# A change to a kernel

A Trainium2 kernel in raw Bass. Each change is traced through the code before it is run; then its result is given, and at the end why.

## The inputs

From the reference program:

~~~python
D_MODEL = 1024
BATCH = 1
SEQ = 1024
DEPTH = 1
D_MIX = D_MODEL
D_RWKV = D_MIX // 2
D_CONV = D_MIX - D_RWKV
HEAD_DIM = 64
N_RWKV_HEADS = D_RWKV // HEAD_DIM
N_CONV_GROUPS = D_CONV // HEAD_DIM
W_LORA = 32
A_LORA = 32
V_LORA = 32
G_LORA = 96
CONV_WIDTH = 31
FFN_CONV_WIDTH = 3
D_FF = 2816
GLU_COLS = 2 * D_CONV
RWKV_COLS = 3 * D_RWKV + W_LORA + A_LORA + G_LORA
COLS_FIRST = GLU_COLS + RWKV_COLS
COLS_REST = COLS_FIRST + V_LORA
RMS_EPS = 1e-6
LN_EPS = 1e-5
GN_EPS = 64e-5
CHUNK = 64
N_META = 16
PAD = CHUNK - N_META
A_KDIM = 128
A_HEADS = D_MODEL // A_KDIM
A_FDIM = A_HEADS * A_KDIM
A_WIDTH = D_MODEL // 2
A_VDIM = A_WIDTH // A_HEADS
POOL_WINDOWS = (2, 4, 8, 16)
B_GROUPS = 4
B_WIDTH = D_MODEL // 2
B_GDIM = B_WIDTH // B_GROUPS
N_BRANCH = 2
SPLITS = (A_FDIM, 2 * A_FDIM, 2 * A_FDIM + A_WIDTH, 2 * A_FDIM + 2 * A_WIDTH,
          2 * A_FDIM + 2 * A_WIDTH + B_WIDTH, 2 * A_FDIM + 2 * A_WIDTH + B_WIDTH + D_MODEL)
CONV_W = 3
EPS = 1e-6
def setup_inputs(seed=0):
    out = dict(first_inputs(seed))
    for name, value in second_inputs(seed + 1).items():
        if name != "x":
            out[name + "_2"] = value
    return out
def setup_inputs(seed=0):
    import zlib
    import numpy as np
    out = dict(_drawn_inputs(seed))
    spreads = {}
    factors = {'decay_up': 3.453,
     'lnx_b': 8.0,
     'cconv_b': 4.359,
     'cln_b': 8.0,
     'ffn_conv_b': 6.46,
     'meta_tokens_2': 4.113,
     'lb_logits_2': 3.359,
     'norm1_g_2': 2.817,
     'b_f_2': 8.0,
     'head_norm_g_2': 5.998,
     'conv_b_2': 64.0,
     'pool_scale_2': 2.812,
     'norm2_g_2': 8.0}
    for name, (base, spread) in spreads.items():
        noise = np.random.default_rng([zlib.crc32(name.encode()), seed]).standard_normal(out[name].shape)
        drawn = base * np.exp(spread * noise) if base else spread * noise
        out[name] = __import__('jax').numpy.asarray(drawn.astype(out[name].dtype))
    for name, factor in factors.items():
        out[name] = (out[name] * factor).astype(out[name].dtype)
    return out
~~~

## The kernel

This version passes the check below. Parts that the changes do not touch are left out, as marked.

~~~python
import itertools
from collections import namedtuple
from contextlib import ExitStack
import concourse.bass as bass
from concourse import mybir
import numpy as np
ALU = mybir.AluOpType
ACT = mybir.ActivationFunctionType
AX = mybir.AxisListType
F32 = mybir.dt.float32
F32R = mybir.dt.float32r
P = 128
T = 1024
D = 1024
# ... lines 15 to 24 left out
H = 8
# ... lines 26 to 50 left out
PIECES, FIRST, ROWS = param_rows()
# ... lines 52 to 76 left out
    return np.ascontiguousarray(np.concatenate(list(out.values()), axis=1).astype(np.float32)), first
CONSTS, CONST_AT = shape_constants()
class Made:
# ... lines 80 to 87 stand in the diff
        eng.wait_ge(self.sem, (j + 1) * self.turn + self.next)
        eng.sem_inc(self.sem, n)
        self.next = (self.next + n) % self.turn
    def by(self, instruction, name):
        assert self.names[self.next] == name, (self.names[self.next], name)
        self.next = (self.next + 1) % self.turn
        instruction.then_inc(self.sem, 1)
    def wait(self, eng, j, name, back=0):
        names = self.before if back else self.names
        eng.wait_ge(self.sem, (j + 1 - back) * self.turn + names.index(name) + 1)
# ... lines 98 to 111 left out
class Scope:
    used = []
    def __init__(self, nc, tag, side="left", at=None):
        self.nc, self.tag, self.side, self.at, self.ctx = nc, tag, side, at, ExitStack()
# ... lines 116 to 119 left out
    def sb(self, name, shape, dt=F32):
        if self.at is None:
            return self.ctx.enter_context(self.nc.sbuf_tensor(f"{self.tag}_{name}", shape, dt, side=self.side))
# ... lines 123 to 125 left out
    def ps(self, name, shape, dt=F32):
        return self.ctx.enter_context(self.nc.psum_tensor(f"{self.tag}_{name}", shape, dt))
# ... lines 128 to 175 left out
def first_norm(nc, ins, consts, table, ident, turned, x_src, gain, hi, lo, col_mu, col_landed, following):
    with Scope(nc, "norm1", at=TOKENS1) as s:
# ... lines 178 to 220 left out
        def scalar(act):
            def statistics(i):
# ... lines 223 to 225 left out
                nc.scalar.activation(stds[:, i:i + 1], sums[:, i:i + 1], ACT.Sqrt, scale=1.0 / D,
                                     bias=eps[:]).then_inc(std_ready, 1)
# ... lines 228 to 242 left out
        def vector(dve):
# ... lines 244 to 249 left out
            def split(i):
                dve.wait_ge(hi_ready, i + 1)
                nc.vector.tensor_tensor(lo[:, :, columns(i)], turned[i % 2][:], hi[:, :, columns(i)].bitcast(F32),
                                        ALU.subtract).then_inc(lo_ready, 1)
# ... lines 254 to 270 left out
        def tensor(pe):
            def turn(i):
# ... lines 273 to 295 left out
class Stream:
    def __init__(self, s, projected, spare):
        self.raw = s.sb("w_raw", [P, KD, P])
# ... lines 299 to 301 left out
        self.landed = [s.sem(f"w_landed{e}") for e in range(2)]
# ... lines 303 to 309 left out
    def load(self, sp, n, slot, src, first=False):
# ... lines 311 to 315 left out
    def split_hi(self, nc, act, n, turn, slot, m=P, first=False):
        act.wait_ge(self.landed[slot], 16 * (turn + 1))
        if not first:
            act.wait_ge(self.product_ready, n - 1)
        nc.scalar.activation(self.hi[:, slot, :, 0:m], self.raw_of(n, m), ACT.Copy).then_inc(
            self.hi_ready, 1)
    def split_lo(self, eng, tensor_tensor, n, slot, m=P):
        eng.wait_ge(self.hi_ready, n + 1)
        tensor_tensor(self.lo[:, slot, :, 0:m], self.raw_of(n, m),
                                self.hi[:, slot, :, 0:m], ALU.subtract).then_inc(self.lo_ready, 1)
# ... lines 326 to 333 left out
def first_projections(nc, ins, table, col_mu, col_landed, hi, lo, c, rkv, low, conv, projected, quarter0):
# ... lines 335 to 337 left out
    order = [("low", 0, 64), ("low", 1, 96)] + [("rkv", n, P) for n in (4, 5, 6, 7, 0, 1, 2, 3, 8, 9, 10, 11)]
    steps = GLU + len(order)
    between = [15, 14, 14, 6] + [6, 6, 7, 6, 6, 5, 6, 7, 6, 0, 6, 6, 5, 0]
    with Scope(nc, "proj1", at=WEIGHTS1) as s:
# ... lines 342 to 391 left out
        def scalar(act):
# ... lines 393 to 395 left out
            def shift(n):
# ... lines 397 to 403 left out
                nc.scalar.activation(shifted[0:m, 1:1 + T], flat[n % 2][0:m, :], ACT.Copy,
                                     scale=mu).then_inc(shifted_ready, 1)
            def seed(f):
                act.wait_ge(st.psum_free, 2 * f + 2)
                column, bias = FIRST["cconv_w"] + f, FIRST["cconv_b"] + f
                nc.scalar.activation(conv[:, f, :], c[:, f, 0:T], ACT.Identity, scale=table[:, column:column + 1],
                                     bias=table[:, bias:bias + 1]).then_inc(projected.seeded, 1)
# ... lines 411 to 426 left out
        def vector(dve):
            def split_lo(n):
                st.split_lo(dve, nc.vector.tensor_tensor, n, n % 2, rows(n))
            def shift(n):
                kind, j, m = order[n - GLU]
                dst = rkv[:, j, :] if kind == "rkv" else low[0:m, j, :]
                column = j if kind == "rkv" else 12 + j
# ... lines 434 to 442 left out
            taps = first_taps(nc, dve, table, c, conv, projected)
# ... lines 444 to 466 left out
def first_taps(nc, dve, table, c, conv, projected):
    todo = iter([(f, t) for f in range(4) for t in range(min(f, 1), CONVW)])
    def taps(n):
        for f, t in itertools.islice(todo, n):
            column = FIRST["cconv_w"] + 4 * t + f
            if t == 0:
                bias = FIRST["cconv_b"] + f
# ... lines 474 to 482 left out
RAWS = 3
EARLY = 4
# ... lines 485 to 503 left out
    order = [(n, 0) for n in ADMIT] + [("lba0", 0), ("lba1", 0)]
# ... lines 505 to 519 left out
def early_wout_buffers(nc, w, hi, lo, rkv, conv):
    def at(offset, name, dt=F32R):
        return Scope(nc, "wout1", at=offset).sb(name, [P, D], dt)
    raw = [at(offset, f"raw{e}", F32) for e, offset in enumerate(WOUT1_SLOTS[2 * EARLY:])]
# ... lines 524 to 528 left out
def recurrence1(nc, ins, consts, table, ident, rkv, low, c, conv, projected, wout):
    place = quarter_pieces()
    CONSTS_LANDED = 16 * 8
    with Scope(nc, "rec1") as s:
# ... lines 533 to 551 left out
        slots = [WEIGHTS1 + n * KD * P * 4 for n in range(7)]
        lba, xt, lm1, xx, lm0, kk, tt = (at(slots[n]).sb(name, shape) for n, (name, shape) in enumerate((
# ... lines 554 to 580 left out
        consts_landed, ups_landed, run_landed, expand_landed, made, low_ready = (
# ... lines 582 to 1566 left out
def project_and_norm(nc, tag, w, hi, lo, x, ident, gain, x_src, following, post_gain=None, x_dst=None,
# ... lines 1568 to 1571 left out
    order = WOUT1_ORDER if early else list(range(KD))
    done = EARLY if early else 0
    with Scope(nc, tag, at=WOUT1_REST if early else STAGE) as s:
        if mixed:
# ... lines 1576 to 1578 left out
            raw = [raws.sb(f"raw{e}", [P, D]) for e in range(RAWS)]
            normed = Scope(nc, tag, at=WOUT2_NORMED).sb("normed", [P, 2, D])
            s.at = WOUT2_REST
        else:
            w_hi, w_lo = ([t[order.index(k)][:] for k in range(KD)] for t in (early.w_hi, early.w_lo))
            raw = early.raw
# ... lines 1585 to 1669 left out
        def gpsimd(pool):
            for n in range(done, KD):
# ... lines 1672 to 1677 left out
                nc.gpsimd.tensor_tensor(w_lo[k], raw[n % RAWS][:], w_hi[k], ALU.subtract).then_inc(w_lo_ready, 1)
# ... lines 1679 to 1688 left out
        def tensor(pe):
# ... lines 1690 to 1697 left out
            def turn(i):
# ... lines 1699 to 1748 left out
        def scalar(act):
            def statistics(i, src, scratch, col, sums_sem, std_sem):
# ... lines 1751 to 1754 left out
                nc.scalar.activation(std[0:m, col:col + 1], sums[0:m, col:col + 1], ACT.Sqrt, scale=1.0 / D,
                                     bias=eps[0:m, :]).then_inc(std_sem, 1)
# ... lines 1757 to 1787 left out
        def vector(dve):
# ... lines 1789 to 1794 left out
            def split(i):
                dve.wait_ge(hi_ready, i + 1)
                vec.tensor_tensor(lo[:, :, columns(i)], turned_of(i)[:, :, 0:rows(i)], hi[:, :, columns(i)].bitcast(F32),
                                  ALU.subtract).then_inc(lo_ready, 1)
# ... lines 1799 to 1801 left out
            if early:
                for n, k in enumerate(order[done:]):
                    dve.wait_ge(src_hi_ready, n + 1)
                    vec.tensor_tensor(lo[:, k, :], early.sources[k], hi[:, k, :].bitcast(F32), ALU.subtract).then_inc(
# ... lines 1806 to 1849 left out
def feed_forward(nc, tag, ins, table, ident, hi, lo, f, second, post_gain, out_dst, x_src=None, gain=None, meta_src=None,
# ... lines 1851 to 1853 left out
    taps, bias = (FIRST["conv_w_2"], FIRST["conv_b_2"]) if second else (FIRST["ffn_conv_w"], FIRST["ffn_conv_b"])
    wide = F1 // P if second else 2 * F1 // P
    groups = F1 // P
    c0 = META if second else 0
    ctx = 2 if second else 0
    func = ACT.Silu if second else ACT.Gelu_apprx_tanh
    half = KD // 2
    DOWN = [f"down{t}" for t in range(2 * NT)]
# ... lines 1862 to 1874 stand in the diff
        low = Scope(nc, tag, at=LOW)
        r03 = slot.sb("r03", [P, 2, half, P])
        w03 = [slot.sb(f"w03{n}", [P, 2, half, P], F32R) for n in ("h", "l")]
# ... lines 1878 to 1880 left out
        S1 = low.sb("S1", [P, half, P])[:]
        low_at = (LOW, S1_at)
        assert low.at <= FEATURES and slot.at <= MIXED
# ... lines 1884 to 1886 left out
        hid_hi, hid_lo = (s.sb(n, [P, 2, T], F32R) for n in ("hid_hi", "hid_lo"))
        y = s.sb("y", [P, 3 * SPAN] if second else [P, 2, T])
        ug, uu = s.sb("ug", [P, ctx + T]), s.sb("uu", [P, T])
# ... lines 1890 to 1892 left out
        R11, R12, R21, R22 = r03[:, 0], r03[:, 1], r12[:, 0], r12[:, 1]
        slots = [(w03[0][:, 0], w03[1][:, 0]), (w12[0][:, 0], w12[1][:, 0]), (w12[0][:, 1], w12[1][:, 1]),
                 (w03[0][:, 1], w03[1][:, 1])]
        y0 = y[:, 0:T] if second else y[:, 0, :]
        staged = uu[:] if second else y[:, 1, :]
# ... lines 1898 to 1903 left out
        d_raw, xbuf = room[:, 0:2, last_half], room[:, 2, last_half]
# ... lines 1905 to 1908 left out
        bank_b, bank_c = out[1][:, 0, :], out[0][:, 2 if second else 1, :]
# ... lines 1910 to 1945 left out
        landed = {n: s.sem(f"landed{n}") for n in ("11", "12", "21", "22")}
        d_landed, last_landed, cleared, first_hi_ready = (
            s.sem(n) for n in ("d_landed", "last_landed", "cleared", "first_hi_ready"))
        act_first = act_names[0:7] + ["hi_P1", "hi_P2", "hi_P6", "hi_P5"] + [n for n in act_names[7:] if n[:2] != "hi"]
        pool_first = pool_names[0:4] + ["lo_P1", "S1", "S3", "S2", "lo_P2", "lo_P6", "lo_P5", "S4"]
        A = Made(s.sem("scalar_made"), act_names)
        V = Made(s.sem("vector_made"), dve_names)
        M = Made(s.sem("tensor_made"), pe_names)
        G = Made(s.sem("pool_made"), pool_names)
# ... lines 1955 to 1965 left out
        else:
            drained, stored, x_ready, lo_ready = join.drained, join.stored, join.x_ready, join.lo_ready
            meta_landed, gains_landed, sums_ready, std_ready, inv_ready = (
                s.sem(n) for n in ("meta_landed", "gains_landed", "sums_ready", "std_ready", "inv_ready"))
            normed_ready, turned_ready, hi_ready = (s.sem(n) for n in ("normed_ready", "turned_ready", "hi_ready"))
            xs_landed = [s.sem(f"xs_landed{e}") for e in range(2)]
        LAST = groups - 1
        ALONE = groups - 4
        def turns(eng, turn):
            for made, first_names, names in ((A, act_first, act_names), (G, pool_first, pool_names),
                                             (M, pe_names, pe_names), (V, dve_names, dve_names)):
                made.order(first_names)
                made.order(names)
# ... lines 1979 to 1989 stand in the diff
        def new_columns(n):
            return slice(META + (n - 1) * P, META + n * P) if n else slice(0, META)
        def new_rows(n):
            return P if n else META
        def load_block(sp, g, name):
            c, k0, dst = {"11": (0, 0, R11), "12": (0, 512, R12), "21": (F1, 0, R21), "22": (F1, 512, R22)}[name]
            sp.dma_start(dst, up[k0:k0 + 512, bass.ds(g * P + c, P)].rearrange("(k p) m -> p k m", p=P)).then_inc(
                landed[name], 16)
# ... lines 1998 to 2007 left out
        def sync(sp):
            def turn(g, par, has_down, first=False, last=False):
# ... lines 2010 to 2013 left out
                if has_down:
                    G.wait(sp, j, "dlo")
                    sp.sem_inc(cleared, 1)
                    load_down(sp, g)
                if not last:
# ... lines 2019 to 2032 stand in the diff
            load_block(sp, 1, "11")
            load_block(sp, 1, "12")
            sp.wait_ge(plain_lo, 2)
            load_block(sp, 1, "21")
            load_block(sp, 1, "22")
            G.order(pool_first)
            G.wait(sp, 0, "S4")
# ... lines 2040 to 2049 stand in the diff
            sp.wait_ge(last_lo_ready, 2)
            load_last(sp, LAST)
            M.wait(sp, j, "P4")
# ... lines 2053 to 2071 left out
        def plain_split_lo(pool, n):
# ... lines 2073 to 2076 left out
            w, raw = plain_operands(n)
            nc.gpsimd.tensor_tensor(w[1][:], raw[:], w[0][:], ALU.subtract).then_inc(plain_lo, 1)
# ... lines 2079 to 2098 left out
        def t_split_lo(eng, tensor_tensor, t, name, sem):
            eng.wait_ge(t_hi_ready, HI_ORDER.index((t, name)) + 1)
            tensor_tensor(t_part(t, name, 1), t_raw_of(t, name), t_part(t, name, 0).bitcast(F32), ALU.subtract).then_inc(
# ... lines 2102 to 2135 left out
        def gpsimd(pool):
            tt = nc.gpsimd.tensor_tensor
            def split_lo(j, name, slot_, raw, back=0):
                A.wait(pool, j, f"hi_{name}")
                G.by(tt(slots[slot_][1], raw, slots[slot_][0], ALU.subtract), f"lo_{name}")
            def next_group(g, j):
                split_lo(j, "P2", 3, R12)
                pool.wait_ge(landed["21"], (g + 2) * 16)
                pool.wait_ge(landed["22"], (g + 2) * 16)
                G.by(tt(S1, R21, R22, ALU.add), "S1")
                pool.wait_ge(landed["11"], (g + 2) * 16)
                G.wait(pool, j, "S1")
                G.by(tt(R21, R11, R21, ALU.subtract), "S3")
                split_lo(j, "P1", 0, R11)
                G.wait(pool, j, "lo_P1")
# ... lines 2151 to 2168 stand in the diff
            plain_split_lo(pool, 1)
            for t, name in POOL_LO[4:7]:
                t_split_lo(pool, tt, t, name, t_pool_lo)
            pool.wait_ge(t_pool_lo, 7)
            G.order(pool_first)
            G.start(pool)
            G.skip(pool, 0, 4)
            split_lo(0, "P1", 0, R11)
            for block in ("21", "22", "11"):
                pool.wait_ge(landed[block], 2 * 16)
            G.by(tt(S1, R21, R22, ALU.add), "S1")
            G.wait(pool, 0, "S1")
            G.by(tt(R21, R11, R21, ALU.subtract), "S3")
            G.by(tt(R11, S1, R11, ALU.subtract), "S2")
            split_lo(0, "P2", 3, R12)
            t_split_lo(pool, tt, 5, "T4", t_pool_lo)
            split_lo(0, "P6", 1, R11)
            split_lo(0, "P5", 2, S1)
            G.wait(pool, 0, "lo_P2")
            G.by(tt(R12, R12, R11, ALU.subtract), "S4")
            turns(pool, turn)
            for n in range(4):
                pool.wait_ge(last_hi_ready, n + 1)
                if n % 2:
                    tt(last_w[n][:, 1, :], r12_flat, last_w[n][:, 0, :], ALU.subtract).then_inc(last_lo_ready, 1)
                else:
                    tt(last_w[n][:, 1, :].rearrange("p (a b) -> p a b", a=2), d_raw,
                       last_w[n][:, 0, :].rearrange("p (a b) -> p a b", a=2), ALU.subtract).then_inc(last_lo_ready, 1)
# ... lines 2197 to 2226 left out
        def tensor(pe):
# ... lines 2228 to 2236 left out
            def gate_product(slot_, k0, fresh):
                if not second:
                    return block_product(slot_, b21 if k0 else b11, [bank_a], fresh)
                return block_product(slot_, (hi, lo), [out[0][:, 0, 0:258], out[0][:, 1, 0:256]], fresh,
# ... lines 2241 to 2243 left out
            def down_tile(par, t):
                i, h = t // 2, t % 2
                for part, (a, b) in enumerate(((hid_hi, d_hi), (hid_lo, d_hi), (hid_hi, d_lo))):
                    mm = nc.tensor.matmul(accs[t % len(accs)], a[:, par, i * P:(i + 1) * P], b[:, h, :],
                                          start=part == 0, stop=part == 2)
                return mm
            def turn(g, par, has_down, first=False, last=False):
# ... lines 2251 to 2257 stand in the diff
                        if first:
                            pe.wait_ge(plain_hid_lo, 1)
                        else:
                            V.wait(pe, j, "hid_lo")
                    for t in range(4 * chunk, 4 * chunk + 4):
                        if t >= len(accs):
                            V.wait(pe, j, f"down{t - len(accs)}")
                        elif t == 0:
                            V.wait(pe, j, DOWN[-1], back=1)
                        M.by(down_tile(1 - par, t), f"down{t}")
                G.wait(pe, j, "lo_P1", back=1)
                A.wait(pe, j, "c11", back=1)
# ... lines 2270 to 2272 left out
                G.wait(pe, j, "lo_P6", back=1)
                V.wait(pe, j, "c21", back=1)
# ... lines 2275 to 2278 left out
                G.wait(pe, j, "lo_P5", back=1)
                V.wait(pe, j, "c12", back=1)
                if first:
                    wait_block(pe, "T1")
                M.by(block_product(2, block_t(T1), [bank_c], True), "P5")
                G.wait(pe, j, "lo_P2", back=1)
                A.wait(pe, j, "x")
                M.by(gate_product(3, half, False), "P2")
                downs(0)
                G.wait(pe, j, "lo_P7")
                V.wait(pe, j, "u2")
                if first:
# ... lines 2291 to 2306 stand in the diff
                        a_hi, a_lo = (hid_hi[:, k], hid_lo[:, k]) if k < 2 else (hid20[k - 2][:, 0], hid20[k - 2][:, 1])
                        w = last_w[k]
                        for part, (a, b) in enumerate(((a_hi, w[:, 0]), (a_lo, w[:, 0]), (a_hi, w[:, 1]))):
# ... lines 2310 to 2327 left out
            M.start(pe)
            dense(pe, 3).then_inc(plain_up, 1)
            pe.wait_ge(plain_lo, 2)
            if second:
                pe.wait_ge(t_step, summed(7, "T1a"))
            plain_product(1, plain_pieces(1)).then_inc(plain_up, 1)
            M.skip(pe, 0, len(pe_names))
            turns(pe, turn)
            j = turn_of(LAST)
            for k in range(4):
                pe.wait_ge(last_lo_ready, k + 1)
                if k == 3:
# ... lines 2340 to 2342 left out
                for i in range(2):
                    if k == 0 and second and i:
                        A.wait(pe, j, "c11")
                        V.wait(pe, j, "c12")
                    last_down(i, [k])
            if second:
                V.wait(pe, j, "c21")
# ... lines 2350 to 2367 left out
        def plain_split_hi(act, n):
            for name in (("21", "22") if n % 2 else ("11", "12")):
                act.wait_ge(landed[name], 16 * (n // 2 + 1))
            if n:
                act.wait_ge(t_pool_lo, 2)
            w, raw = plain_operands(n)
            nc.scalar.activation(w[0][:], raw[:], ACT.Copy).then_inc(plain_hi, 1)
        def first_hi(act):
            plain_split_hi(act, 0)
        def scalar(act):
            activation = nc.scalar.activation
            def column(g, at, e):
                return table[:, bass.ds(g + (at + e * (F1 // P)), 1)]
            def statistics(n, src, scratch, col, sums_sem, std_sem):
# ... lines 2382 to 2384 left out
                activation(std[0:m, col:col + 1], sums[0:m, col:col + 1], ACT.Sqrt, scale=1.0 / D,
                           bias=eps[0:m, :]).then_inc(std_sem, 1)
# ... lines 2387 to 2396 left out
            def plain_conv(n):
# ... lines 2398 to 2407 left out
                activation(dst, src, ACT.Identity, scale=column(g, taps + 2 * wide, e), bias=column(g, bias, e)).then_inc(
# ... lines 2409 to 2413 left out
            def plain_hidden_hi(g):
# ... lines 2415 to 2419 left out
                activation(hid_hi[:, g % 2, :], staged, ACT.Copy).then_inc(plain_hid_hi, 1)
# ... lines 2421 to 2430 left out
            def turn(g, par, has_down, first=False, last=False):
                j = turn_of(g)
                def split_hi(name, slot_, raw):
                    A.by(activation(slots[slot_][0], raw, ACT.Copy), f"hi_{name}")
                if has_down:
# ... lines 2436 to 2443 stand in the diff
                M.wait(act, j, "P1")
                G.wait(act, j, "S3", back=1)
                split_hi("P7", 0, R21)
                if first:
                    A.skip(act, j, 1)
                else:
                    V.wait(act, j, "hid")
                    M.wait(act, j, "P6")
                    dst = hid20[0][:, 0, :] if last else hid_hi[:, 1 - par, :]
                    A.by(activation(dst, staged, ACT.Copy), "hid_hi")
                M.wait(act, j, "P6")
                G.wait(act, j, "S4", back=1)
                split_hi("P3", 1, R12)
                M.wait(act, j, "P5")
                act.wait_ge(landed["22"], (g + 1) * 16)
                split_hi("P4", 2, R22)
                if last:
                    last_split(0)
                M.wait(act, j, "P2")
                V.wait(act, j, "tapgb", back=1)
                if first:
                    act.wait_ge(t_dve_lo, len(DVE_LO))
                if second:
                    activation(ug[:, 0:2], flat[0][:, 0:2], ACT.Copy)
# ... lines 2468 to 2505 stand in the diff
                t_split_hi(act, t, name)
            act.wait_ge(t_pool_lo, 6)
            t_split_hi(act, 4, "T4")
            plain_conv(0)
            for t, name in HI_ORDER[9:11]:
                t_split_hi(act, t, name)
            A.order(act_first)
            G.order(pool_first)
            A.start(act)
            A.skip(act, 0, 7)
            for name, slot_, raw, block in (("P1", 0, R11, "11"), ("P2", 3, R12, "12")):
                act.wait_ge(landed[block], 2 * 16)
                act.wait_ge(plain_up, 1)
                A.by(activation(slots[slot_][0], raw, ACT.Copy), f"hi_{name}")
# ... lines 2520 to 2524 left out
            G.wait(act, 0, "S2")
# ... lines 2526 to 2535 left out
            if not second:
                act.wait_ge(meta_landed, 16)
                V.wait(act, j, "tapgb")
                statistics(0, meta, ug[0:META, 0:D], 0, sums_ready, std_ready)
            act.wait_ge(last_hid, 1)
            activation(hid20[1][:, 0, :], staged, ACT.Copy).then_inc(last_hid_hi, 1)
# ... lines 2542 to 2564 left out
        def vector(dve):
            vec = nc.vector
            def column(g, at, e):
                return table[:, bass.ds(g + (at + e * (F1 // P)), 1)]
# ... lines 2569 to 2576 left out
            def scale(i):
# ... lines 2578 to 2592 left out
            def split_tile(n):
                dve.wait_ge(hi_ready, n + 1)
                cols = new_columns(n)
                vec.tensor_tensor(new_lo[:, :, cols], turned[(n + 1) % 2][:, :, 0:new_rows(n)], new_hi[:, :, cols].bitcast(F32),
                                  ALU.subtract).then_inc(lo_ready, 1)
# ... lines 2598 to 2614 left out
            def plain_hidden(g):
                dve.wait_ge(plain_g, g + 1)
                if second:
# ... lines 2618 to 2622 left out
                    vec.tensor_tensor(staged[:, at:T], flat[1][:, at:T], y[:, 2 * SPAN:3 * SPAN], ALU.mult).then_inc(
# ... lines 2624 to 2626 left out
                else:
                    dve.wait_ge(plain_tap, 2 * g + 2)
                    vec.tensor_tensor(staged, staged, y[:, 0, :], ALU.mult).then_inc(plain_hid, 1)
            def plain_hidden_lo(g):
                dve.wait_ge(plain_hid_hi, g + 1)
                vec.tensor_tensor(hid_lo[:, g % 2, :], staged, hid_hi[:, g % 2, :].bitcast(F32), ALU.subtract).then_inc(
                    plain_hid_lo, 1)
            def add_down(t):
                dst = f[:, t // 2, (t % 2) * 512:(t % 2) * 512 + 512]
# ... lines 2636 to 2644 stand in the diff
                        V.by(add_down(t), f"down{t}")
                def tap(dst, src, e, back, name):
                    at = taps + (2 - back) * wide
                    if second:
                        V.by(vec.scalar_tensor_tensor(dst, src[:, 2 - back:2 - back + T], column(g, at, e), dst, ALU.mult,
                                                      ALU.add), name)
                    else:
                        V.by(vec.scalar_tensor_tensor(dst[:, back:T], src[:, 0:T - back], column(g, at, e), dst[:, back:T],
# ... lines 2653 to 2655 left out
                else:
                    A.wait(dve, j, "gelu", back=1)
                    V.wait(dve, j, "c21" if second else "tapub", back=1)
                    V.by(vec.tensor_tensor(staged, staged, y0, ALU.mult), "hid")
                M.wait(dve, j, "P6")
                A.wait(dve, j, "x")
                late = ug[:, ctx + 512:ctx + T]
                if first:
                    dve.wait_ge(t_dve_lo, len(DVE_LO))
                V.by(vec.tensor_tensor(late, bank_b, xbuf, ALU.add), "u2")
                if first:
                    V.skip(dve, j, 1)
                else:
                    A.wait(dve, j, "hid_hi")
# ... lines 2670 to 2688 stand in the diff
                downs(9, 10)
# ... lines 2690 to 2697 stand in the diff
                    tap(staged, uu, 1, 1, "tapua")
                downs(14)
                if not second:
# ... lines 2701 to 2706 stand in the diff
            for t, name in DVE_LO[0:4]:
                t_split_lo(dve, vec.tensor_tensor, t, name, t_dve_lo)
            plain_taps(0)
            token_sums(dve, 5, None, ("T4",))
            for t in (6, 7):
# ... lines 2712 to 2724 left out
            A.wait(dve, j, "gelu")
            V.wait(dve, j, "c21" if second else "tapub")
            vec.tensor_tensor(staged, staged, y0, ALU.mult).then_inc(last_hid, 1)
# ... lines 2728 to 2731 left out
            vec.tensor_tensor(hid20[1][:, 1, :], staged, hid20[1][:, 0, :].bitcast(F32), ALU.subtract).then_inc(
# ... lines 2733 to 2767 left out
UNITS = 4
UNIT = 2 * P
# ... lines 2770 to 2788 left out
    order = []
# ... lines 2790 to 2808 left out
def mixer2(nc, ins, consts, table, ident, hi, lo, proj, oa, ob, join, branch):
    w = ins["w_in_2"][0]
    place = mixer_pieces()
    slots = H * UNITS
# ... lines 2813 to 2815 left out
    with Scope(nc, "mix2", at=STAGE) as s:
        slot = Scope(nc, "mix2", at=SLOT)
        raw = slot.sb("raw", [P, KD, P])
        kt = s.sb("kt", [P, 2, 2, P])
        S = s.sb("S", [P, 2, N])
# ... lines 2821 to 2837 left out
        wide = UNIT + TAIL2
# ... lines 2839 to 2899 left out
        def await_piece(eng, name, n):
            b, count = place[name, n]
            eng.wait_ge(e_ready[b], count)
        def await_taken(eng, name, n):
            b, count = place[name, n]
            eng.wait_ge(e_free[b], count)
        def await_block_taken(eng, blk):
            for b in (1, 2):
                await_taken(eng, "dense", piece(blk, b))
        def load_raw(sp, n):
            blk = BLOCKS2[n]
            sp.dma_start(raw[:], w[:, blk * P:(blk + 1) * P].rearrange("(k p) m -> p k m", p=P)).then_inc(raw_landed, 16)
# ... lines 2912 to 2931 left out
        def gpsimd(pool):
            tt = nc.gpsimd.tensor_tensor
# ... lines 2934 to 2986 left out
        def scalar(act):
# ... lines 2988 to 3029 left out
            def activate_head(h):
                await_block_taken(act, FS + h)
                await_block_taken(act, QS + h)
                activation(sf[:, h % 2, :], sf[:, h % 2, :], ACT.Sigmoid,
                           bias=table[:, FIRST["b_f_2"] + h:FIRST["b_f_2"] + h + 1])
# ... lines 3035 to 3532 left out
    raw = [at(a, f"raw{e}", [P, KD, P]) for e, a in enumerate((108544, 182528))]
# ... lines 3534 to 3541 left out
    raw, w_hi, w_lo, gates, oa, ob = buffers
# ... lines 3543 to 3612 left out
        vec = nc.vector
# ... lines 3614 to 3644 left out
        second = [blk2.sb(n, [P, KD, T2P], F32R)[:, :, 0:T2] for n in ("hi", "lo")]
# ... lines 3646 to 3717 left out
~~~

## The check

Each version is built for the chip and then run in the instruction-level simulator with its race detector on. The run must end, and the outputs must be finite and agree with the reference within bounds. A version can fail by a data race, a semaphore race, a deadlock, NaN or inf, wrong values, a read of memory that it has not written, or a refusal by the build. The simulator fills memory that was never written with NaN and refuses most reads of bytes that still belong to an earlier tile. The race detector takes semaphore waits and drains, with what follows from them, as order. Queue order serves between TensorE's matmuls and transposes, except in the row-tile case below; on another engine it does not order a compute instruction's write after an earlier compute instruction's read, whatever the distance. It also counts as data races, when nothing orders them, two engines on one PSUM bank and 32-partition quadrant, reads included; two matmuls from different row tiles of one tiling mode into one bank and quadrant; and two Pool instructions in which different Q7 cores both read or both write the same 16 partitions, the cores being counted from each operand's start partition. A wait on an engine's compute instruction covers its earlier compute instructions. Most reads of SBUF or PSUM bytes last written under another tensor's name are refused, padding included.

## Change 1, to the kernel above

~~~diff
--- before.py
+++ after.py
@@ -80,8 +80,10 @@
     def __init__(self, sem, names):
         self.sem, self.names, self.before, self.turn, self.next = sem, list(names), list(names), len(names), 0
     def order(self, names):
-        assert sorted(names) == sorted(self.names)
         self.before, self.names = self.names, list(names)
+    def fill(self, eng, j, names):
+        assert self.next == len(names)
+        self.skip(eng, j, self.turn - len(names))
     def start(self, eng):
         eng.sem_inc(self.sem, self.turn)
     def skip(self, eng, j, n):
@@ -1862,13 +1864,21 @@
     CHUNKS = [DOWN[0:4], DOWN[4:8], DOWN[8:12], DOWN[12:16]]
     act_names = ["dhi", "x", "hi_P7", "hid_hi", "hi_P3", "hi_P4", "c11", "hi_P2", "hi_P1", "hi_P6", "convg", "gelu", "hi_P5"]
     pool_names = ["dlo", "lo_P7", "lo_P3", "lo_P4", "lo_P2", "S1", "S3", "lo_P1", "S2", "S4", "lo_P6", "lo_P5"]
-    dve_names = ["hid", "u2", "hid_lo"] + CHUNKS[0] + ["u3", "c22"] + CHUNKS[1] + ["c12", "down8", "tapga", "down9",
+    dve_names = ["hid", "u2", "hid_lo", "s5"] + CHUNKS[0] + ["c22"] + CHUNKS[1] + ["c12", "down8", "tapga", "down9",
                  "down10", "tapgb", "down11", "c21", "down12", "down13"]
     if second:
         dve_names += ["down14", "down15"]
     else:
         act_names += ["convu"]
         dve_names += ["tapua", "down14", "tapub", "down15"]
+    dve_alone = ["hid", "u2", "hid_lo", "lo_P3", "lo_P4", "s5", "c22", "c12", "c21", "tapga", "tapgb"]
+    act_alone = ["x", "hi_P7", "hid_hi", "hi_P3", "hi_P4", "c11", "hi_P2", "hi_P1", "convg", "hi_P6", "hi_P5"]
+    pool_alone = ["lo_P7", "S1", "S3", "lo_P1", "S2", "lo_P6", "lo_P5", "lo_P2", "S4"]
+    pe_alone = ["P1", "P6", "P5", "P2", "P7", "P3", "P4"]
+    if not second:
+        dve_alone += ["tapua", "tapub"]
+        act_alone += ["convu"]
+    act_alone += ["gelu"]
     pe_names = ["P1", "P6", "P5", "P2"] + CHUNKS[0] + ["P7"] + CHUNKS[1] + ["P3"] + CHUNKS[2] + ["P4"] + CHUNKS[3]
     with Scope(nc, tag, at=STAGE if second else STAGE1) as s:
         slot = Scope(nc, tag, at=SLOT)
@@ -1979,11 +1989,15 @@
             turn(1, 1, True, first=True)
             A.order(act_names)
             G.order(pool_names)
+            V.order(dve_names)
+            M.order(pe_names)
             turn(2, 0, True)
             with eng.Fori(0, (ALONE - 2) // 2) as h:
                 turn(2 * h + 3, 1, True)
                 turn(2 * h + 4, 0, True)
             for g in range(ALONE + 1, groups):
+                for made, alone in ((A, act_alone), (G, pool_alone), (V, dve_alone), (M, pe_alone)):
+                    made.order(alone)
                 turn(g, g % 2, False, last=g == LAST)
         def turn_of(g):
             return g
@@ -2019,14 +2033,14 @@
                     G.wait(sp, j, "lo_P7")
                     sp.sem_inc(cleared, 1)
                     load_block(sp, g + 1, "21")
-                    G.wait(sp, j, "lo_P3")
+                    (G if has_down else V).wait(sp, j, "lo_P3")
                     sp.sem_inc(cleared, 1)
                     load_block(sp, g + 1, "12")
-                    G.wait(sp, j, "lo_P4")
+                    (G if has_down else V).wait(sp, j, "lo_P4")
                     sp.sem_inc(cleared, 1)
                     load_block(sp, g + 1, "22")
                     if not (isinstance(g, int) and g + 2 > LAST):
-                        G.wait(sp, j, "lo_P6")
+                        G.wait(sp, j, "lo_P6" if has_down else "S4")
                         sp.sem_inc(cleared, 1)
                         load_block(sp, g + 2, "11")
             sp.wait_ge(plain_lo, 1)
@@ -2040,10 +2054,10 @@
             load_block(sp, 2, "11")
             turns(sp, turn)
             j = turn_of(LAST)
-            G.wait(sp, j, "lo_P3")
+            V.wait(sp, j, "lo_P3")
             if following is not None:
                 following.first_load(sp)
-            G.wait(sp, j, "lo_P4")
+            V.wait(sp, j, "lo_P4")
             load_last(sp, LAST - 2)
             sp.wait_ge(last_lo_ready, 1)
             load_down(sp, LAST - 1)
@@ -2151,18 +2165,34 @@
                 G.by(tt(R11, S1, R11, ALU.subtract), "S2")
                 G.wait(pool, j, "S2")
                 G.by(tt(R12, R12, R11, ALU.subtract), "S4")
+            def next_group_alone(g, j):
+                pool.wait_ge(landed["21"], (g + 2) * 16)
+                pool.wait_ge(landed["22"], (g + 2) * 16)
+                G.by(tt(S1, R21, R22, ALU.add), "S1")
+                pool.wait_ge(landed["11"], (g + 2) * 16)
+                G.wait(pool, j, "S1")
+                G.by(tt(R21, R11, R21, ALU.subtract), "S3")
+                split_lo(j, "P1", 0, R11)
+                G.wait(pool, j, "lo_P1")
+                G.by(tt(R11, S1, R11, ALU.subtract), "S2")
+                split_lo(j, "P6", 1, R11)
+                split_lo(j, "P5", 2, S1)
+                split_lo(j, "P2", 3, R12)
+                G.wait(pool, j, "lo_P2")
+                G.by(tt(R12, R12, R11, ALU.subtract), "S4")
             def turn(g, par, has_down, first=False, last=False):
                 j = turn_of(g)
                 if has_down:
                     A.wait(pool, j, "dhi")
                     G.by(tt(d_lo, d_raw, d_hi, ALU.subtract), "dlo")
-                else:
-                    G.skip(pool, j, 1)
                 split_lo(j, "P7", 0, R21)
+                if not has_down:
+                    if not last:
+                        next_group_alone(g, j)
+                        G.fill(pool, j, pool_alone)
+                    return
                 split_lo(j, "P3", 1, R12)
                 split_lo(j, "P4", 2, R22)
-                if last:
-                    return
                 next_group(g, j)
                 split_lo(j, "P6", 1, R11)
                 split_lo(j, "P5", 2, S1)
@@ -2251,7 +2281,6 @@
                 j = turn_of(g)
                 def downs(chunk):
                     if not has_down:
-                        M.skip(pe, j, 4)
                         return
                     if chunk == 0:
                         G.wait(pe, j, "dlo")
@@ -2291,16 +2320,20 @@
                     wait_block(pe, "T3")
                 M.by(block_product(0, block_t(T3), [bank_b], False), "P7")
                 downs(1)
-                G.wait(pe, j, "lo_P3")
-                V.wait(pe, j, "c22")
+                if has_down:
+                    G.wait(pe, j, "lo_P3")
+                V.wait(pe, j, "s5")
                 M.by(block_product(1, b22, [bank_c], False), "P3")
                 downs(2)
-                G.wait(pe, j, "lo_P4")
-                V.wait(pe, j, "u3")
+                if has_down:
+                    G.wait(pe, j, "lo_P4")
+                V.wait(pe, j, "c22")
                 if first:
                     wait_block(pe, "T4")
                 M.by(block_product(2, block_t(T4), [bank_b], False), "P4")
                 downs(3)
+                if not has_down and not last:
+                    M.fill(pe, j, pe_alone)
             def last_down(i, ks):
                 for h in range(2):
                     for k in ks:
@@ -2436,8 +2469,6 @@
                     act.wait_ge(d_landed, g * 16)
                     M.wait(act, j, DOWN[-1], back=1)
                     A.by(activation(d_hi, d_raw, ACT.Copy), "dhi")
-                else:
-                    A.skip(act, j, 1)
                 M.wait(act, j, "P1")
                 V.wait(act, j, "c21", back=1)
                 A.by(activation(xbuf.rearrange("p (a b) -> p a b", a=2) if second else xbuf, a_main, ACT.Copy), "x")
@@ -2468,38 +2499,51 @@
                     A.by(activation(ug[:, 2:514].rearrange("p (a b) -> p a b", a=2), a_main, ACT.Copy), "c11")
                 else:
                     A.by(activation(ug[:, 0:512], a_main, ACT.Copy), "c11")
+                def convolve_gate():
+                    V.wait(act, j, "c12")
+                    V.wait(act, j, "hid")
+                    A.wait(act, j, "c11")
+                    A.by(activation(y0, ug[:, ctx:ctx + T], ACT.Identity, scale=column(g, taps + 2 * wide, 0),
+                                    bias=column(g, bias, 0)), "convg")
+                def activate():
+                    V.wait(act, j, "tapgb")
+                    A.by(activation(y0, y0, func), "gelu")
+                def convolve_up():
+                    if not second:
+                        V.wait(act, j, "c21")
+                        V.wait(act, j, "hid_lo")
+                        A.by(activation(staged, uu[:], ACT.Identity, scale=column(g, taps + 2 * wide, 1),
+                                        bias=column(g, bias, 1)), "convu")
                 if last:
-                    A.skip(act, j, 3)
                     last_split(1)
-                else:
-                    act.wait_ge(landed["12"], (g + 2) * 16)
-                    split_hi("P2", 3, R12)
-                    act.wait_ge(landed["11"], (g + 2) * 16)
-                    M.wait(act, j, "P7")
-                    split_hi("P1", 0, R11)
-                    G.wait(act, j, "S2")
-                    M.wait(act, j, "P3")
-                    split_hi("P6", 1, R11)
-                V.wait(act, j, "c12")
-                V.wait(act, j, "hid")
-                A.wait(act, j, "c11")
-                A.by(activation(y0, ug[:, ctx:ctx + T], ACT.Identity, scale=column(g, taps + 2 * wide, 0),
-                                bias=column(g, bias, 0)), "convg")
-                V.wait(act, j, "tapgb")
-                A.by(activation(y0, y0, func), "gelu")
-                if last:
-                    A.skip(act, j, 1)
+                    A.skip(act, j, 2)
+                    convolve_gate()
+                    A.skip(act, j, 2)
                     M.wait(act, j, "P7")
                     last_split(2)
-                else:
-                    G.wait(act, j, "S1")
-                    M.wait(act, j, "P4")
-                    split_hi("P5", 2, S1)
-                if not second:
-                    V.wait(act, j, "c21")
-                    V.wait(act, j, "hid_lo")
-                    A.by(activation(staged, uu[:], ACT.Identity, scale=column(g, taps + 2 * wide, 1),
-                                    bias=column(g, bias, 1)), "convu")
+                    convolve_up()
+                    activate()
+                    return
+                act.wait_ge(landed["12"], (g + 2) * 16)
+                split_hi("P2", 3, R12)
+                act.wait_ge(landed["11"], (g + 2) * 16)
+                M.wait(act, j, "P7")
+                split_hi("P1", 0, R11)
+                if not has_down:
+                    convolve_gate()
+                G.wait(act, j, "S2")
+                M.wait(act, j, "P3")
+                split_hi("P6", 1, R11)
+                if has_down:
+                    convolve_gate()
+                    activate()
+                G.wait(act, j, "S1")
+                M.wait(act, j, "P4")
+                split_hi("P5", 2, S1)
+                convolve_up()
+                if not has_down:
+                    activate()
+                    A.fill(act, j, act_alone)
             for t, name in HI_ORDER[4:6]:
                 t_split_hi(act, t, name)
             for t, name in HI_ORDER[6:8]:
@@ -2636,9 +2680,14 @@
                 return vec.tensor_tensor(dst, accs[t % len(accs)], dst, ALU.add)
             def turn(g, par, has_down, first=False, last=False):
                 j = turn_of(g)
+                def alone_lo(name, slot_, raw):
+                    A.wait(dve, j, f"hi_{name}")
+                    V.by(vec.tensor_tensor(slots[slot_][1], raw, slots[slot_][0].bitcast(F32), ALU.subtract), f"lo_{name}")
+                def sum_21():
+                    M.wait(dve, j, "P4")
+                    V.by(vec.tensor_tensor(uu[:, 0:512], bank_b, xbuf, ALU.add), "c21")
                 def downs(*ts):
                     if not has_down:
-                        V.skip(dve, j, len(ts))
                         return
                     for t in ts:
                         M.wait(dve, j, f"down{t}")
@@ -2670,19 +2719,25 @@
                     hh, hl = ((hid20[0][:, 0, :], hid20[0][:, 1, :]) if last else
                               (hid_hi[:, 1 - par, :], hid_lo[:, 1 - par, :]))
                     V.by(vec.tensor_tensor(hl, staged, hh.bitcast(F32), ALU.subtract), "hid_lo")
-                downs(0, 1, 2, 3)
-                M.wait(dve, j, "P7")
+                if not has_down:
+                    alone_lo("P3", 1, R12)
+                    alone_lo("P4", 2, R22)
+                M.wait(dve, j, "P5")
                 if second and first:
                     dve.wait_ge(plain_hid_lo, 1)
                     dve.wait_ge(plain_hid_hi, 1)
                 elif second:
                     V.wait(dve, j, "hid_lo")
-                V.by(vec.tensor_tensor(uu[:, 512:T], bank_b, xbuf, ALU.add), "u3")
-                V.wait(dve, j, "u3")
-                V.by(vec.tensor_tensor(uu[:, 512:T], bank_c, uu[:, 512:T], ALU.add), "c22")
+                V.by(vec.tensor_tensor(uu[:, 512:T], bank_c, xbuf, ALU.add), "s5")
+                downs(0, 1, 2, 3)
+                M.wait(dve, j, "P7")
+                V.wait(dve, j, "s5")
+                V.by(vec.tensor_tensor(uu[:, 512:T], bank_b, uu[:, 512:T], ALU.add), "c22")
                 downs(4, 5, 6, 7)
                 M.wait(dve, j, "P3")
                 V.by(vec.tensor_tensor(late, bank_c, late, ALU.add), "c12")
+                if not has_down:
+                    sum_21()
                 downs(8)
                 A.wait(dve, j, "convg")
                 tap(y0, ug, 0, 1, "tapga")
@@ -2690,8 +2745,8 @@
                 V.wait(dve, j, "tapga")
                 tap(y0, ug, 0, 2, "tapgb")
                 downs(11)
-                M.wait(dve, j, "P4")
-                V.by(vec.tensor_tensor(uu[:, 0:512], bank_b, xbuf, ALU.add), "c21")
+                if has_down:
+                    sum_21()
                 downs(12, 13)
                 if not second:
                     A.wait(dve, j, "convu")
@@ -2701,6 +2756,8 @@
                     V.wait(dve, j, "tapua")
                     tap(staged, uu, 1, 2, "tapub")
                 downs(15)
+                if not has_down and not last:
+                    V.fill(dve, j, dve_alone)
             vec.memset(eps[:], RMS_EPS).then_inc(eps_ready, 1)
             V.start(dve)
             V.skip(dve, 0, len(dve_names))
~~~

### Trace

1. Hunks, in order.
 - `Made.order` loses its assertion. `fill` skips a turn's unused increments.
 - `dve_names`: "u3" goes and "s5" comes. Lists `dve_alone`, `act_alone`, `pool_alone` and `pe_alone` appear.
 - `turns`: orders V and M too, and every turn g > ALONE uses the alone lists.
 - `sync.turn`: in alone turns lo_P3 and lo_P4 are waited on V, and block "11" on S4.
 - `sync` tail: `G.wait(sp, j, "lo_P3")` and `"lo_P4"` become V waits.
 - Pool: `next_group_alone`; alone turns make only lo_P7 and that; the last turn makes only lo_P7.
 - PE: no skip of downs; P3 waits s5, P4 waits c22, and the lo waits on G apply only with downs.
 - Scalar: convg, gelu and convu are moved; skips change; `fill` is added.
 - Vector: `alone_lo` for P3 and P4, s5 from bank_c, c22 from bank_b, c21 earlier in alone turns, `fill`.

2. Do the lists match the code order?
 - Pool alone: lo_P7, S1, S3, lo_P1, S2, lo_P6, lo_P5, lo_P2, S4. That is nine, equal to `len(pool_alone)`; the fill is 12 - 9 = 3.
 - Vector alone: hid, u2, hid_lo, lo_P3, lo_P4, s5, c22, c12, c21, tapga, tapgb, and with convu also tapua, tapub. This matches 11 or 13.
 - Scalar alone: x, hi_P7, hid_hi, hi_P3, hi_P4, c11, hi_P2, hi_P1, convg, hi_P6, hi_P5, (convu), gelu. It has 12 of 13 entries, or 13 of 14; fill 1.
 - Scalar last: the two `A.skip(act, j, 2)` stand for hi_P2, hi_P1 and then hi_P6, hi_P5, which are the right places.
 - PE alone: 7 of 23.
 The assertions in `by` and `fill` hold.

3. Do `back=1` waits find their index? In the first alone turn `before` is the full list and in later ones the alone list. lo_P1, lo_P6, lo_P5, lo_P2, S3, S4, c11, c12, c21, tapgb, gelu and tapub appear in each relevant list. `DOWN[-1]` is waited only under has_down. No lookup fails.

4. PSUM, middle turn. P5 writes bank_c fresh; V waits `M.wait(dve, j, "P5")` and reads it in s5; P3 writes bank_c after `V.wait(pe, j, "s5")`. P7 writes bank_b after `V.wait(pe, j, "u2")`; c22 reads it after P7; P4 waits c22. So uu's upper half is (bank_c + x) + bank_b, the old sum in another order. Each of these bank handovers is closed by one of these waits.

5. s5 writes uu sooner. In normal turns hid waits tapub (or c21) of the previous turn, and tapua had waited convu. In the second network uu is `staged`, and `V.wait(dve, j, "hid_lo")` follows the wait on hid_hi, so both reads are over. xbuf is rewritten only after c21 back, which lies after s5 on the same engine.

6. Split products in alone turns. `alone_lo("P3", 1, R12)` waits hi_P3, which waited P6 and S4 back; P3's wait on s5 covers lo_P3, and P4's wait on c22 covers lo_P4. The load of "12" waits V lo_P3, and "22" waits V lo_P4. S1 is rewritten only after landed["21"], whose load followed G lo_P7 and with it all earlier Pool reads. S4 rewrites R12 after lo_P2, and block "11" waits for S4, later than lo_P6's read of R11. These close.

7. Deadlock in an alone turn? hi_P2 needs landed "12", that load needs V lo_P3, and that needs hi_P3, earlier on Scalar. convg needs c12 and P3, with s5 from P5 before it. S2 needs hi_P1, issued before Scalar's `G.wait(act, j, "S2")`. hi_P5 needs P4, which needs c22. convu needs c21, which needs P4. No cycle appears.

8. The sync tail. The old waits were on G at lo_P3 and lo_P4, and a wait on an engine's compute instruction covers its earlier compute instructions: they covered Pool's lo_P7 of the last turn. What replaces that cover? In the last turn Pool still runs `split_lo(j, "P7", 0, R21)`, which reads R21, and waits only hi_P7. Sync in the last turn makes no G wait, because that part stands under `if not last:`.
 Chain behind V lo_P4: V waits hi_P4; Scalar's hi_P4 waits P5 and landed["22"], with hi_P3 waiting P6 and S4 back. P5 waits lo_P5 back. Earlier V instructions wait gelu back, P6, x and hid_hi. G lo_P7 of turn LAST is waited first by PE before P7, which comes after P5 and P2. Nothing in the chain reaches it.

9. What does `load_last(sp, LAST - 2)` write? Its body is left out. The consumers show the rotation: Pool's `for n in range(4)` takes `d_raw` for even n and `r12_flat` for odd n, and the tail alternates load_last(LAST-2), load_down(LAST-1), load_last(LAST). Thus load_last fills `r12_flat`. The printed `R21, R22 = r12[:, 0], r12[:, 1]` makes R21 half of r12, so the name points at R21 and R22 together. The old wait on lo_P4, which covers the last readers of R22 and R21, fits this.
 So the DMA write over R21 is now ordered after V's read of R22 but not after Pool's read of R21. The Trainium skill describes the engines as independent processors joined only by semaphores, so position in time supplies no order. This is a data race on every run of the detector.

10. A second place. gpsimd's prologue calls `split_lo(0, "P2", 3, R12)`, whose `A.wait` uses whatever list A holds; only `G.order(pool_first)` is set there. If another engine was traced first, A now holds `act_alone`: hi_P1 waits count 8 and hi_P2 waits count 7, while act_first makes hi_P2 the ninth. The wait passes before hi_P2 has written w03, and no other wait covers it. Formerly act_names gave hi_P1 count 9, which covered hi_P2. The tracing order is in left-out lines, though `sync` is defined first. This would be another data race, an unordered read after write, met earlier in the run.

11. Weighing. The lists, banks and most buffers close and no deadlock shows. Step 9 depends on one inferred alias that its names support, step 10 on tracing order; both lead to the same kind of failure. The forecast is a data race: Pool's hi_P2 operand if the list is stale, otherwise the DMA into r12 against Pool's lo_P7 in the last turn.

Verdict before the run: it fails with a data race (chance of passing: 10 in 100).

### Result

The version failed with a data race.

~~~text
RaceCondition: Single-core race (core 0)
READ(ffn1_w03h_7130) without proper synchronization with prior op WRITE(ffn1_w03h_7130) which is Activation instruction #359, but this READ is only synchronized with Activation instructions through #358.
Prior Instruction I-16329 : ACT Activation wait:S[ffn1_plain_up]>=1 out=[dt.float32r@ffn1_w03h_7130_set+512:[[1024, 128], [1, 512]]] in=[dt.float32@ffn1_r03_7129_set+512:[[1024, 128], [1, 512]], 0, 1, 0] func=ActivationFunctionType.Copy  update:S[ffn1_scalar_made]++1
Current Instruction I-7590 :  PL TensorTensor wait:S[ffn1_scalar_made]>=21 out=[dt.float32r@ffn1_w03l_7131_set+512:[[1024, 128], [1, 512]]] in=[dt.float32@ffn1_r03_7129_set+512:[[1024, 128], [1, 512]], dt.float32r@ffn1_w03h_7130_set+512:[[1024, 128], [1, 512]]] op=AluOpType.subtract  update:S[ffn1_pool_made]++1
~~~

## Trying a fix

Step 10 found it. With ffn1's 14-entry turn, the wait for 21 is 14 + 7, hi_P2's place in act_alone; act_first needs 23. Instruction #358 is hi_P1 and #359 hi_P2. Pool must order A itself. Step 9's lost lo_P7 cover is mended too.

~~~diff
--- before.py
+++ after.py
@@ -2055,4 +2055,5 @@
             turns(sp, turn)
             j = turn_of(LAST)
+            G.wait(sp, j, "lo_P7")
             V.wait(sp, j, "lo_P3")
             if following is not None:
@@ -2201,4 +2202,5 @@
                 t_split_lo(pool, tt, t, name, t_pool_lo)
             pool.wait_ge(t_pool_lo, 7)
+            A.order(act_first)
             G.order(pool_first)
             G.start(pool)
~~~

With act_first in force, Pool waits for 23 before reading w03h, and its other prologue waits keep 22, 24 and 25. `turns` then sets the same pair of lists as before. The added wait on lo_P7 orders the tail DMAs after Pool's last read of R21; lo_P7 needs only hi_P7, so no cycle arises. The remaining risk is a left-out buffer or tail wait in the alone turns, which leaves passing likely but not certain. Chance of passing: 77 in 100.

The patched version passed the check.

The run confirms that the prologue order was the fault it stopped on, and that no further fault shows; the patched version was not run on a chip. `A.order(act_first)` cures that fault. The wait on lo_P7 was never tested alone, so its need is unproven: it rests on the left-out body of `load_last`. It also holds back `following.first_load(sp)`, an overlap given up if that load touches no byte lo_P7 uses.

## Why change 1 failed

The rule that decides the case is that, where no other wait or drain covers the instruction needed, a waiter must wait for at least the count which its producer reaches with it; a later count also covers it. The count comes from the list that A holds when the waiting engine's code is built, so it follows from the code's own arithmetic; the Trainium skill has engines synchronize only through semaphores.

In the kernel before, `turns` left A on `act_names`, and the lo_P1 wait was 14 + 9 = 23. By luck that covered hi_P2, so Pool's read of w03h was ordered although its own list was already the wrong one.

A chip can read slot 3 before Scalar writes it, though S1, S3 and S2 run between and make that unlikely; not run.

The trace in hindsight. Step 10 decided it, with the right counts 7, 8 and 9; its condition, that another engine was traced before Pool, rested on left-out lines, and the message's 21 confirms it.

Step 9 overreaches: "a data race on every run of the detector" has no run behind it, since `load_last`'s body is left out and the failing run stopped earlier, in the prologue. The doubt stays open, but the patched version adds `G.wait(sp, j, "lo_P7")` before both `following.first_load(sp)` and `load_last(sp, LAST - 2)`, so it does not have that gap.

The counts in step 2 (9, 11 or 13, 12 or 13, 7 of 23) recount correctly, and the patched version does not touch those lists.

To carry over. When a change gives a turn its own order of semaphore counts in shared build-time state, recompute each wait outside the loop, prologues above all, from the list that state holds when that engine's code is traced.
